# A change to a kernel

A Trainium2 kernel in Tile. Each change is traced through the code before it is run; then its result is given, and at the end why.

## The inputs

From the reference program:

~~~python
D_MODEL = 1024
BATCH = 1
SEQ = 256
DEPTH = 2
HEAD_DIM = 64
ROPE_THETA = 10000.0
A_Q_HEADS = 8
A_KV_HEADS = 2
A_WINDOW = 128
A_BLOCK = 128
B_Q_HEADS = 8
B_Q_RANK = 256
B_IDX_HEADS = 8
B_IDX_DIM = HEAD_DIM
B_TOPK_MAX = 256
B_QBLOCK = 128
C_HEADS = 16
C_BLOCK = 256
C_TOPK = 3
C_QCHUNK = 16
D_FF = 4 * D_MODEL
N_EVEN = (DEPTH + 1) // 2
N_ODD = DEPTH // 2
DN_ALPHA = (2 * DEPTH) ** 0.25
DN_BETA = (8 * DEPTH) ** -0.25
LN_EPS = 1e-5
RMS_EPS = 1e-6
AB_WIDTHS = (A_Q_HEADS * HEAD_DIM, A_KV_HEADS * HEAD_DIM, A_KV_HEADS * HEAD_DIM,
             B_Q_RANK, HEAD_DIM, HEAD_DIM, B_IDX_DIM, B_IDX_HEADS)
AB_IN_WIDTH = sum(AB_WIDTHS)
AB_MIX_WIDTH = (A_Q_HEADS + B_Q_HEADS) * HEAD_DIM
C_WIDTH = C_HEADS * HEAD_DIM
N_A_LAYERS = DEPTH // 2
N_B_LAYERS = DEPTH - N_A_LAYERS
HGRN_EXPAND = 128
HGRN_HEADS = D_MODEL // HGRN_EXPAND
HGRN_DK = HGRN_EXPAND
HGRN_DV = D_MODEL // HGRN_HEADS
HGRN_CHUNK = 64
MLA_HEADS = 16
MLA_NOPE = 128
MLA_ROPE = 64
MLA_V = 128
def setup_inputs(seed=0):
    out = dict(first_inputs(seed))
    for name, value in second_inputs(seed + 1).items():
        if name != "x":
            out[name + "_2"] = value
    return out
def setup_inputs(seed=0):
    import zlib
    import numpy as np
    out = dict(_drawn_inputs(seed))
    spreads = {}
    factors = {'ab_q_norm': 8.0,
     'ab_sinks': 6.295,
     'hgrn_norm_2': 3.351,
     'hgrn_g_norm_2': 4.693,
     'mla_norm_2': 8.0,
     'mla_q_norm_2': 8.0,
     'kv_in_norm_2': 8.0,
     'kv_norm_2': 8.0,
     'final_norm_2': 8.807,
     'mlp_norm_2': 4.258}
    for name, (base, spread) in spreads.items():
        noise = np.random.default_rng([zlib.crc32(name.encode()), seed]).standard_normal(out[name].shape)
        drawn = base * np.exp(spread * noise) if base else spread * noise
        out[name] = __import__('jax').numpy.asarray(drawn.astype(out[name].dtype))
    for name, factor in factors.items():
        out[name] = (out[name] * factor).astype(out[name].dtype)
    return out
~~~

## The kernel

This version passes the check below. Parts that the changes do not touch are left out, as marked.

~~~python
import math
from contextlib import ExitStack
import concourse.bass as bass
import concourse.tile as tile
from concourse import mybir
DT = mybir.dt
F32 = DT.float32
F32R = DT.float32r
BF16 = DT.bfloat16
U8 = DT.uint8
I32 = DT.int32
AF = mybir.ActivationFunctionType
ALU = mybir.AluOpType
AX = mybir.AxisListType
PSUM = bass.MemoryType.PSUM
D = 1024
KT = 8
ALPHA = 4.0 ** 0.25
LN_EPS = 1e-5
RMS_EPS = 1e-6
NEG = -1e30
FILL = -3e38
NTOP = 64
COLS = {}
# ... lines 25 to 36 stand in the diff
                  ("dup", 128)]:
    CST[_name] = (_n, _k)
    _n += _k
NCST = _n
NEARLY = CST["rope2"][0]
class Weights:
    def __init__(self, hi, lo, cuts):
        self.hi, self.lo, self.cuts = hi, lo, cuts
# ... lines 45 to 56 left out
        self.tiles, self.cut = tiles, cut
# ... lines 58 to 61 left out
class Stream:
    def __init__(self, kb, load_ahead):
        self.kb = kb
        self.items = []
        self.index = {}
# ... lines 67 to 71 left out
        self.raw = {}
        self.held, self.behind = (), ()
        self.extra = set()
    def hold(self, key, a, b, behind):
        i = self.index[key]
        self.held, self.behind = range(i + a, i + b), [x.ins if hasattr(x, "ins") else x for x in behind]
    def add(self, key, src, cols, cuts=None, gains=None, fn=None, step=512, f32=False, extra=False):
        self.index[key] = len(self.items)
        self.items.append((key, src, cols, gains, fn, step, cuts, f32))
        if extra:
            self.extra.add(key)
    def _load_to(self, i):
        kb = self.kb
        while self.nload <= min(i, len(self.items) - 1):
            key, src, cols = self.items[self.nload][:3]
# ... lines 87 to 93 left out
            raw = kb.pw.tile([128, 2048], F32, tag="raw", name=f"raw_{self.nload}", bufs=kb.RAW)
# ... lines 95 to 97 left out
    def _pieces(self, i):
        kb = self.kb
        nc = kb.nc
        key, src, cols, gains, fn, step, cuts, f32 = self.items[i]
        raw = self.raw.pop(i)
# ... lines 103 to 115 left out
        for a, b, g in gains:
            def pc(a=a, b=b, g=g):
                i, s = w.at(slice(a, b))
                if i == len(his):
                    pool, n = (kb.pw2, 2) if key in self.extra else (kb.pw, kb.HL)
                    his.append(pool.tile([128, kb.HW], F32R, tag="whi", name=kb.nm("whi"), bufs=n))
                    los.append(pool.tile([128, kb.HW], F32R, tag="wlo", name=kb.nm("wlo"), bufs=n))
                hi, lo = his[i][:, s], los[i][:, s]
                if g is None:
                    nc.scalar.activation(hi, raw[:, a:b], AF.Copy)
                    nc.vector.tensor_tensor(lo, raw[:, a:b], hi.bitcast(F32), op=ALU.subtract)
                else:
                    nc.scalar.activation(hi, raw[:, a:b], AF.Identity, scale=g)
                    nc.vector.scalar_tensor_tensor(lo, raw[:, a:b], g, hi.bitcast(F32),
                                                   op0=ALU.mult, op1=ALU.subtract)
# ... lines 131 to 151 left out
    def need(self, i):
        while self.nsplit <= i or (self.nsplit == i + 1 and self.queue):
            self.pump(1)
# ... lines 155 to 158 left out
class Kern:
    RAW = 4
    HW = 1024
# ... lines 162 to 170 left out
    def nm(self, s):
        self.uid += 1
        return f"{s}_{self.uid}"
    def ps(self, tag="scr", dtype=F32, shape=None):
        bufs = {"acc": 4, "scr": 2, "o": 2}[tag]
        return self.pp.tile([128, 512], dtype, tag=tag, name=self.nm(tag), bufs=bufs)
    def col(self, name, k=0, n=1):
        o, _ = COLS[name]
        return self.cols[:, o + k:o + k + n]
# ... lines 180 to 182 left out
        mm(ps, xh, wh, start=start, stop=False)
        mm(ps, xh, wl, start=False, stop=False)
        mm(ps, xl, wh, start=False, stop=stop)
# ... lines 186 to 193 left out
        mm(ps, wh, xh, start=start, stop=False)
        mm(ps, wh, xl, start=False, stop=False)
        mm(ps, wl, xh, start=False, stop=stop)
# ... lines 197 to 202 left out
    def small(self, n=1, tag=None, bufs=8):
        return self.psm.tile([128, n], F32, tag=tag or f"sm{n}", name=self.nm("sm"), bufs=bufs)
    def tm(self, name):
        return self.px.tile([128, 1024], F32, tag="tm", name=self.nm(name), bufs=8)
    def split_evac(self, hi, lo, ps, gain=None):
# ... lines 208 to 232 left out
            f = self.px.tile([128, 4, 128], F32, tag="w512", name=self.nm("aff"), bufs=4)
# ... lines 234 to 239 left out
    def setup(self):
        tc, nc, ctx, A = self.tc, self.nc, self.ctx, self.aps
        E = ctx.enter_context
        self.pc = E(tc.tile_pool(name="pc", bufs=1))
        self.pw = E(tc.tile_pool(name="pw", bufs=1))
        self.px = E(tc.tile_pool(name="px", bufs=1))
        self.psm = E(tc.tile_pool(name="psm", bufs=1))
        self.pp = E(tc.tile_pool(name="pp", bufs=1, space=PSUM))
        pc = self.pc
# ... lines 249 to 258 left out
        self.ident = c("ident")
# ... lines 260 to 263 left out
        self.sink = pc.tile([128, 8], F32, tag="sink", name="sink")
        self.mhalf = pc.tile([128, 8], F32, tag="mhalf", name="mhalf")
        nc.gpsimd.memset(self.mhalf, -0.5)
        self.ones = pc.tile([128, 128], F32, tag="ones", name="ones")
        nc.gpsimd.memset(self.ones, 1.0)
    def setup_late(self):
        nc, A, pc, c = self.nc, self.aps, self.pc, self.c
# ... lines 271 to 287 left out
    def rope1_tables(self):
        nc, pc = self.nc, self.pc
# ... lines 290 to 299 left out
        k = self.px.tile([128, 2, 32], F32, tag="rp", name="rk", bufs=6)
        nc.vector.tensor_scalar(k, ang, 1.0 / tp, MAGIC, op0=ALU.mult, op1=ALU.add)
        k2 = self.px.tile([128, 2, 32], F32, tag="rp", name="rk2", bufs=6)
        nc.vector.tensor_scalar(k2, k, -MAGIC, None, op0=ALU.add)
        r = ang
        for cc in (C1, C2, C3):
            r2 = self.px.tile([128, 2, 32], F32, tag="rp", name=self.nm("rr"), bufs=6)
# ... lines 307 to 309 left out
        rc = self.px.tile([128, 2, 2, 32], F32, tag="rpc", name="rc", bufs=1)
        nc.vector.tensor_scalar(rc[:, :, 1, :], r, PI, -PI, op0=ALU.min, op1=ALU.max)
        q = self.px.tile([128, 2, 32], F32, tag="rp", name="rq", bufs=6)
        nc.vector.tensor_scalar(q, r, math.pi / 2, None, op0=ALU.add)
        w = self.px.tile([128, 2, 32], F32, tag="rp", name="rw", bufs=6)
        nc.vector.tensor_scalar(w, q, math.pi, -tp, op0=ALU.is_gt, op1=ALU.mult)
        w2 = self.px.tile([128, 2, 32], F32, tag="rp", name="rw2", bufs=6)
        nc.vector.tensor_tensor(w2, q, w, op=ALU.add)
        nc.vector.tensor_scalar(rc[:, :, 0, :], w2, PI, -PI, op0=ALU.min, op1=ALU.max)
        sc = self.px.tile([128, 2, 2, 32], F32, tag="rpc2", name="sc", bufs=1)
        nc.scalar.activation(sc.rearrange("p a b c -> p (a b c)"), rc.rearrange("p a b c -> p (a b c)"), AF.Sin)
        tab = pc.tile([128, 2, 2, 2, 32], F32, tag="rtab", name="rtab")
# ... lines 322 to 328 left out
    def rope(self, out, src, nh, cos, sin):
        nc = self.nc
        a = self.px.tile([128, nh * 64], F32, tag="w512", name=self.nm("rpa"), bufs=4)
        b = self.px.tile([128, nh * 64], F32, tag="w512", name=self.nm("rpb"), bufs=4)
# ... lines 333 to 335 left out
        nc.vector.tensor_tensor(a3, s3, cos[:, None, :].to_broadcast([128, nh, 64]), op=ALU.mult)
        nc.vector.tensor_tensor(b3[:, :, 0:32], s3[:, :, 32:64],
                                sin[:, None, 0:32].to_broadcast([128, nh, 32]), op=ALU.mult)
        nc.vector.tensor_tensor(b3[:, :, 32:64], s3[:, :, 0:32],
                                sin[:, None, 32:64].to_broadcast([128, nh, 32]), op=ALU.mult)
        nc.vector.tensor_tensor(out, a, b, op=ALU.add)
    def ada_begin(self, i):
        acc = self.pc.tile([128, 24], F32, tag=f"adaacc{i}", name=f"adaacc{i}")
        mod = self.pc.tile([128, 24], F32, tag=f"adamod{i}", name=f"adamod{i}")
        return acc, mod
    def ada_piece(self, raw, j, acc, n):
        nc = self.nc
        def pc():
            junk = self.p1.tile([128, 1024], BF16, tag="junk", name=self.nm("junk"), bufs=1)
# ... lines 350 to 355 stand in the diff
        d = self.tm("diag").rearrange("p (a b) -> p a b", a=8)
        self.nc.gpsimd.tensor_tensor(d, self.ident[:, None, :].to_broadcast([128, 8, 128]),
                                     cols[:, :, None].to_broadcast([128, 8, 128]), op=ALU.mult)
        return d
    def bcast_diag(self, dst, d):
        nc = self.nc
        for g in range(2):
            p = self.ps("o")
            nc.tensor.matmul(p, self.ones, d[:, 4 * g:4 * g + 4, :].rearrange("p a b -> p (a b)"), start=True, stop=True)
            nc.scalar.activation(dst[:, g * 512:(g + 1) * 512], p, AF.Copy, scale=1.0 / ALPHA)
    def attn_scores(self, t, heads, qk, mask, scale, sink=None, norm_act=False):
        nc = self.nc
        nh = len(heads)
        nk = 512 // nh
        s = self.ps()
        nc.tensor.matmul(s, self.identb, mask, start=True, stop=False)
        ops = qk(heads, t, nk)
        for i, (j, n, q, k) in enumerate(ops):
            o = s[:, j * nk:(j + n) * nk]
            if n == 2:
                o = o.rearrange("p (a b) -> p a b", a=2)
            nc.tensor.matmul(o, q, k, start=False, stop=(i == len(ops) - 1))
        mx = self.small(nh, tag="mx")
        nc.vector.tensor_reduce(mx, s.rearrange("p (h k) -> p h k", h=nh), axis=AX.X, op=ALU.max)
        ng = self.small(nh, tag="ng")
        if sink is None:
            nc.vector.tensor_scalar(ng, mx, -scale, None, op0=ALU.mult)
        else:
            m = self.small(nh, tag="mxs")
            nc.vector.scalar_tensor_tensor(m, mx, scale, sink, op0=ALU.mult, op1=ALU.max)
            nc.vector.tensor_scalar(ng, m, -1.0, None, op0=ALU.mult)
        pt = self.pa.tile([128, 512], F32, tag="pt", name=self.nm("pt"), bufs=3)
        sm = self.small(nh, tag="sum")
        for j in range(nh):
            nc.scalar.activation(pt[:, j * nk:(j + 1) * nk], s[:, j * nk:(j + 1) * nk], AF.Exp,
                                 scale=scale, bias=ng[:, j:j + 1], accum_out=sm[:, j:j + 1])
        if sink is not None:
            e = self.small(nh, tag="es")
            nc.vector.tensor_tensor(e, sink, ng, op=ALU.add)
            es = self.small(nh, tag="es2")
            nc.scalar.activation(es, e, AF.Exp)
            sm2 = self.small(nh, tag="sum2")
            nc.vector.tensor_tensor(sm2, sm, es, op=ALU.add)
            sm = sm2
        rv = self.small(nh, tag="rv")
        nc.vector.reciprocal(rv, sm)
        for j in range(nh):
            sl = slice(j * nk, (j + 1) * nk)
            if norm_act:
                nc.scalar.activation(pt[:, sl], pt[:, sl], AF.Identity, scale=rv[:, j:j + 1])
            else:
                nc.vector.tensor_scalar(pt[:, sl], pt[:, sl], rv[:, j:j + 1], None, op0=ALU.mult)
        return pt
# ... lines 409 to 416 left out
    def attn_pv(self, t, heads, pT, v, o, split=True):
# ... lines 418 to 448 left out
            tmp = self.px.tile([128, 512], F32, tag="w512", name=self.nm("lnt"), bufs=4)
# ... lines 450 to 456 left out
        nm = self.small(1, tag="nm")
# ... lines 458 to 473 left out
                    nc.vector.tensor_tensor(gs, self.col("ln_g", 24, 8), self.col("hgrn_norm", 0, 8), op=ALU.mult)
                    nc.vector.tensor_tensor(gb, self.col("ln_b", 24, 8), self.col("hgrn_norm", 0, 8), op=ALU.mult)
# ... lines 476 to 508 left out
        nc.vector.tensor_tensor(s, self.col("ln_g", 8 * li, 8), mod[:, 8:16], op=ALU.mult)
        nc.vector.tensor_tensor(b, self.col("ln_b", 8 * li, 8), mod[:, 8:16], op=ALU.mult)
# ... lines 511 to 519 left out
    def mlp_items(self, name, extra=None):
        S, A = self.S, self.aps
# ... lines 522 to 528 left out
    def mlp(self, name, xT, hook=None, head=0):
        nc = self.nc
        xh, xl = xT
        acc = [[self.ps("acc") for _ in range(2)] for _ in range(2)]
# ... lines 533 to 543 left out
        if head:
# ... lines 545 to 552 left out
            for j in range(head):
                p = self.ps("o")
                for t in range(2):
# ... lines 556 to 559 left out
                    for ft in range(2):
                        nc.tensor.transpose(p[:, ft * 256 + t * 128:ft * 256 + t * 128 + 128],
                                            f[:, ft * 128:ft * 128 + 128], self.ident)
                hp[j] = p
        for j in range(16):
# ... lines 565 to 574 left out
            for ft in range(2):
                for kt in range(KT):
                    c = slice(kt * 256 + ft * 128, kt * 256 + ft * 128 + 128)
                    self.mmB(p[:, ft * 256:ft * 256 + 256], wt, c, xh[:, kt, :], xl[:, kt, :],
                             kt == 0, kt == KT - 1)
# ... lines 580 to 594 left out
        for j in (14, 15):
            wt = self.S.get((name, 2, j))
            for kt in range(2):
                parts.append((lambda t, j=j, kt=kt: tuple(a[:, kt * 256 + t * 128:kt * 256 + t * 128 + 128]
# ... lines 599 to 601 left out
    def mixer_ab(self, gate, early):
        nc, A, S = self.nc, self.aps, self.S
        acc0, mod0 = self.ada0
        for i in range(2):
            sl = slice(i * 512, i * 512 + 512)
            p = self.ps("o")
            nc.tensor.matmul(p, self.ones[0:1, :], self.crow[0:1, sl], start=True, stop=True)
# ... lines 609 to 614 stand in the diff
        cb = self.col("ada_b", 0, 96).rearrange("p (i w k) -> p i w k", i=4, w=3)
        nc.vector.tensor_copy(ab[:, :, 0, :], cb[:, :, 0, :])
        nc.vector.tensor_scalar(ab[:, :, 1:3, :].rearrange("p i w k -> p i (w k)"),
                                cb[:, :, 1:3, :].rearrange("p i w k -> p i (w k)"), 1.0, None, op0=ALU.add)
        m2 = mod0.rearrange("p (w k) -> p w k", w=3)
        a2 = acc0.rearrange("p (w k) -> p w k", w=3)
        b2 = self.adab[:, 0:24].rearrange("p (w k) -> p w k", w=3)
        xT = self.px.tile([128, KT, 256], F32, tag="xTh", name="hT", bufs=1)
        for kt in range(KT):
            if kt == 0:
                self.xtok = []
                for t in range(2):
                    x = self.tm("xt")
                    nc.sync.dma_start(x, A["x"][t * 128:(t + 1) * 128, :])
                    self.xtok.append(x)
                p0 = [self.ps("acc"), self.ps("acc")]
            if kt % 2 == 0:
                xp = self.ps("o")
                for k in range(2):
                    for t in range(2):
                        nc.tensor.transpose(xp[:, k * 256 + t * 128:k * 256 + t * 128 + 128],
                                            self.xtok[t][:, (kt + k) * 128:(kt + k) * 128 + 128], self.ident)
            S.need(S.index[("ada00", kt)])
            nc.vector.tensor_tensor(m2[:, 0:2, kt], a2[:, 0:2, kt], b2[:, 0:2, kt], op=ALU.add)
            nc.scalar.activation(xT[:, kt, :], xp[:, (kt % 2) * 256:(kt % 2) * 256 + 256], AF.Identity,
                                 scale=mod0[:, 8 + kt:9 + kt], bias=mod0[:, kt:kt + 1])
            if kt % 4 == 0:
                wt = S.get(("abin", 0, kt // 4))
            for t in range(2):
                k = kt % 4
                self.mm(p0[t][:, :456], (xT[:, kt, t * 128:t * 128 + 128],), wt, slice(k * 456, k * 456 + 456),
                        kt == 0, kt == KT - 1)
        cqT = self.pa.tile([128, 2, 256], F32, tag="cqT", name="cqT", bufs=1)
        kd, iw, bv, av, akd = [], [], [], [], []
        pT = self.ps("o")
        for t in range(2):
            p = p0[t]
            sq = self.px.tile([128, 256], F32, tag="sqj", name=self.nm("sqj"), bufs=2)
            ss = self.small(1, tag="ss")
            nc.scalar.activation(sq, p[:, 0:256], AF.Square, accum_out=ss)
            rs = self.small(1, tag="rs")
            self.rsqrt(rs, ss, 1.0 / 256, RMS_EPS)
            cn = self.pa.tile([128, 256], F32, tag="cn", name=self.nm("cn"), bufs=2)
            nc.vector.tensor_scalar(cn, p[:, 0:256], rs, None, op0=ALU.mult)
            for kt in range(2):
                nc.tensor.transpose(pT[:, kt * 256 + t * 128:kt * 256 + t * 128 + 128],
                                    cn[:, kt * 128:kt * 128 + 128], self.ident)
        for kt in range(2):
            nc.scalar.activation(cqT[:, kt, :], pT[:, kt * 256:kt * 256 + 256], AF.Identity,
                                 scale=self.col("ab_q_norm", kt))
# ... lines 665 to 668 left out
                p = self.ps(("acc", "scr")[nb])
# ... lines 670 to 720 left out
        self.sel_last = [None, None]
        def index_scores(t):
            nk = 128 * (t + 1)
            nh = 512 // nk
            sc = self.pa.tile([128, 256], F32, tag="isc", name=self.nm("isc"), bufs=2)
            for u in range(8 // nh):
# ... lines 727 to 731 left out
                rl = self.pa.tile([128, 512], F32, tag="pT", name=self.nm("rl"), bufs=2)
# ... lines 733 to 742 left out
        def select(t, sc):
# ... lines 744 to 746 left out
            for r in range(NTOP // 8):
                m8 = self.small(8, tag="m8")
                nc.vector.max(m8, w[:, :nk])
                if r < NTOP // 8 - 1:
                    w2 = self.pa.tile([128, 256], F32, tag="mr", name=self.nm("mr"), bufs=2)
# ... lines 752 to 754 left out
            gt = self.pa.tile([128, 256], F32, tag="sel", name=self.nm("gt"), bufs=4)
            cnt = self.small(1, tag="cnt")
            nc.vector.tensor_scalar(gt[:, :nk], sc[:, :nk], thr, 0.0, op0=ALU.is_gt, op1=ALU.add, accum_out=cnt)
            eq = self.pa.tile([128, 256], F32, tag="sel", name=self.nm("eq"), bufs=4)
            nc.vector.tensor_scalar(eq[:, :nk], sc[:, :nk], thr, None, op0=ALU.is_equal)
            cum = self.pa.tile([128, 256], F32, tag="sel", name=self.nm("cum"), bufs=4)
            nc.vector.tensor_tensor_scan(cum[:, :nk], eq[:, :nk], self.zero[:, :nk], 0.0, op0=ALU.add, op1=ALU.add)
            rem = self.small(1, tag="rem")
# ... lines 763 to 765 left out
            s4 = eq
            nc.vector.tensor_scalar(s4[:, :nk], gt[:, :nk], -1.0, -NEG, op0=ALU.add, op1=ALU.mult)
            nc.vector.tensor_tensor(s4[:, nk - 128:nk], s4[:, nk - 128:nk], self.c("lower"), op=ALU.add)
            mk = self.pa.tile([128, 512], BF16, tag="smask", name=self.nm("smask"), bufs=2)
            self.sel_last[t] = nc.vector.tensor_copy(mk.rearrange("p (h k) -> p h k", k=nk),
                                  s4[:, None, :nk].to_broadcast([128, 512 // nk, nk]))
            smask[t] = mk
        oT = {}
# ... lines 774 to 780 stand in the diff
                self.attn_pv(t, heads, pT, v,
                             lambda h: op[0][half(h), (h // 2) * 128:(h // 2) * 128 + 128])
                if heads[-1] == 7:
                    ts = slice(t * 128, t * 128 + 128)
                    p3 = op[0].rearrange("p (a b) -> p a b", a=4)
                    if base == 1:
                        if base not in oT:
                            oT[base] = [self.px.tile([128, 4, 256], F32R, tag="tm", name=self.nm("oT"), bufs=8)
                                        for _ in range(2)]
                        self.split_evac(oT[base][0][:, :, ts], oT[base][1][:, :, ts], p3)
                    else:
                        if base not in oT:
                            oT[base] = [self.px.tile([128, 4, 256], F32, tag="tm", name=self.nm("oT"), bufs=8)]
                        nc.scalar.activation(oT[base][0][:, :, ts], p3, AF.Copy)
                    done(t)
            return s1, s2
        def units(qT, kT, kidx, mask, v, base, done, sink=None):
            def qk(hs, t, nk):
# ... lines 799 to 801 left out
            for t in range(2):
                nh = 4 if t == 0 else 2
                op = [None]
                for u in range(8 // nh):
                    hs = list(range(u * nh, u * nh + nh))
                    us.append(unit(t, hs, qk, mask[t], 0.125, v, op, base, done,
                                   None if sink is None else self.sink[:, hs[0]:hs[0] + nh]))
            return us
        sc = [index_scores(t) for t in range(2)]
        pq = [self.ps("acc"), self.ps("acc")]
        for c in range(2):
            wt = S.get(("abin", 1, c))
            for t in range(2):
                for k in range(4):
                    x = slice(t * 128, t * 128 + 128)
                    q = 4 * c + k
                    self.mm(pq[t], (xT[:, q, x],), wt, slice(k * 512, k * 512 + 512),
# ... lines 819 to 828 stand in the diff
        def window():
            wt = S.get(("abin", 2, 0))
            pk = self.ps("acc")
            for t in range(2):
                for q in range(KT):
                    x = slice(t * 128, t * 128 + 128)
                    self.mm(pk[:, t * 256:t * 256 + 256], (xT[:, q, x],), wt,
                            slice(q * 256, q * 256 + 256), q == 0, q == KT - 1)
            for t in range(2):
                akd.append(rope_keys(t, pk[:, t * 256:t * 256 + 128], "akd"))
                v_ = self.pa.tile([128, 128], F32, tag="av", name=self.nm("av"), bufs=2)
                nc.scalar.activation(v_, pk[:, t * 256 + 128:t * 256 + 256], AF.Copy)
                av.append(v_)
            keysT(akd, kTa)
            ropeT(pq, aqT, "aq")
        def out_proj(base):
            parts = []
            for kt in range(4):
                if kt % 2 == 0:
                    wt = S.get(("about", 2 * base + kt // 2))
                parts.append((lambda t, kt=kt: tuple(o[:, kt, t * 128:t * 128 + 128] for o in oT[base]), wt, kt % 2))
# ... lines 850 to 855 left out
                            acc[tt][nb] = self.ps("acc")
                        c = slice(k * 1024 + nb * 512, k * 1024 + nb * 512 + 512)
                        self.mm(acc[tt][nb], lhs(tt), wt, c, i == 0, False)
        cm = lambda m: m.rearrange("p a b c -> p (a b c)")
        ua = units(aqT, kTa, lambda h: h // 4, [self.m_c0.rearrange("p a b -> p (a b)"), cm(self.m_w1)],
                   lambda h, b: av[b][:, (h // 4) * 64:(h // 4) * 64 + 64], 0, lambda t: None, sink=self.sink)
        ub = units(bqT, kTb, lambda h: 0, [lambda: smask[0], lambda: smask[1]],
                   lambda h, b: bv[b][:, 0:64], 1, lambda t: None)
# ... lines 864 to 872 stand in the diff
                out_proj(0)
                early(acc)
        self.attention(ub + ua, hook=hook)
        hook(12)
        return acc
    def mixer_c(self, xT, hook=None):
        nc, S = self.nc, self.S
# ... lines 880 to 882 left out
        for i in range(2):
            k = self.pa.tile([128, 2, 2, 256], F32, tag=f"ckT{i}", name=f"ckT{i}")
            nc.gpsimd.memset(k[0:64, :, 1, :], 0.0)
            nc.gpsimd.memset(k[64:128, :, 0, :], 0.0)
            ckT.append(k)
        def half(h):
            return slice(64 * (h % 2), 64 * (h % 2) + 64)
        def project(g):
            qkp = [self.ps("acc"), self.ps("acc")]
            vp = self.ps("acc")
            def qk(c, t, wt):
                for k in range(4):
# ... lines 895 to 897 left out
                    self.mmA(qkp[t], xh[:, kt, x], xl[:, kt, x], wt, w, kt == 0, kt == KT - 1)
            def val(t, wt):
                for kt in range(KT):
                    x = slice(t * 128, t * 128 + 128)
                    w = slice(kt * 256, kt * 256 + 256)
                    self.mmA(vp[:, t * 256:t * 256 + 256], xh[:, kt, x], xl[:, kt, x], wt, w,
                             kt == 0, kt == KT - 1)
            if g == 0:
                ws = [S.get(("cqk", g, c)) for c in range(2)]
                for c in range(2):
                    qk(c, 0, ws[c])
                wv = S.get(("cv", g))
                val(0, wv)
                for c in range(2):
                    qk(c, 1, ws[c])
                val(1, wv)
            else:
                for c in range(2):
                    wt = S.get(("cqk", g, c))
                    for t in range(2):
                        qk(c, t, wt)
# ... lines 919 to 921 left out
            v = self.pa.tile([128, 512], F32, tag="cvs", name=self.nm("cvs"), bufs=2)
# ... lines 923 to 938 left out
        def units(g, qT, kT, v):
            op = [None]
            def qk(hs, t, nk):
# ... lines 942 to 969 left out
        acc = [[self.ps("acc") for _ in range(2)] for _ in range(2)]
# ... lines 971 to 1006 left out
    def add_resid(self, acc, h, t, scale=None):
# ... lines 1008 to 1031 left out
        nc, S = self.nc, self.S
# ... lines 1033 to 1054 left out
            vp = [self.ps("acc"), self.ps("acc")]
# ... lines 1056 to 1080 left out
        acc = [[None, None], [None, None]]
# ... lines 1082 to 1189 left out
                            acc[t][nb] = self.ps("acc")
# ... lines 1191 to 1209 left out
        self.tail(acc, [(lambda t, k=k: tuple(a[:, k * 256 + t * 128:k * 256 + t * 128 + 128] for a in (yh, yl)), wt, k)
                        for k in range(2)], False)
        return acc
    def mixer_mla(self, xT, rstd):
        nc, S = self.nc, self.S
        xh, xl = xT
        pa = self.pa
        lat = [self.ps("acc"), self.ps("acc")]
# ... lines 1218 to 1226 left out
        kp = self.ps("acc")
        for kt in range(KT):
# ... lines 1229 to 1256 left out
                qp = self.ps("acc")
# ... lines 1258 to 1261 left out
                r = self.px.tile([128, 512], F32, tag="w512", name=self.nm("mqr"), bufs=4)
# ... lines 1263 to 1286 left out
                p = self.ps("acc")
# ... lines 1288 to 1301 left out
                    p = self.ps("acc")
# ... lines 1303 to 1311 left out
        def qk(hs, t, nk):
# ... lines 1313 to 1319 left out
        acc = [[None, None], [None, None]]
        scale = 192.0 ** -0.5
# ... lines 1322 to 1335 left out
                            acc[t][nb] = self.ps("acc")
                        c = slice(k * 1024 + nb * 512, k * 1024 + nb * 512 + 512)
                        self.mm(acc[t][nb], lhs(t), wt, c, g == 0 and i == 0, False)
        def mk(g, t, hs):
            def s1():
                m = (self.m_c0.rearrange("p a b -> p (a b)"), self.m_c1.rearrange("p a b c -> p (a b c)"))[t]
                return self.attn_scores(t, hs, qk, m, scale)
            def s2(pT):
                if hs[0] % 4 == 0:
                    state["o"] = self.ps("o")
                    mo = self.px.tile([128, 2, 512], F32R, tag="tm", name=self.nm("mo"), bufs=8)
# ... lines 1347 to 1366 left out
    def schedule_items(self):
        S, A = self.S, self.aps
        self.adas = [self.ada_begin(i) for i in range(4)]
        self.ada0 = self.adas[0]
        acc0, mod0 = self.ada0
        for kt in range(KT):
            def fn(raw, kt=kt):
                return [self.ada_piece(raw, 0, acc0, kt), self.ada_piece(raw, 1, acc0, 8 + kt)]
            S.add(("ada00", kt), A["ada"][kt], 2048, fn=fn)
            if kt % 4 == 0:
                S.add(("abin", 0, kt // 4), A["ab_in0"][kt // 4], 1824, f32=True)
        S.add("uq", A["ab_uq"], 2048, f32=True)
# ... lines 1379 to 1391 stand in the diff
                if j < 8:
                    ps = [self.ada_piece(raw, 0, acc, j), self.ada_piece(raw, 1, acc, 8 + j)]
                else:
                    ps = [self.ada_piece(raw, q, acc, 16 + 2 * (j - 8) + q) for q in range(2)]
                if j == 7:
                    ps.append(lambda: self.ada_bias(mod, acc, i, 0, 16))
                if j == 11:
                    ps.append(lambda: self.ada_bias(mod, acc, i, 16, 24))
                return ps
# ... lines 1401 to 1410 stand in the diff
            ex.setdefault(n + 1 if n < 4 else n - 2, []).append(lambda i=i, j=j: ada(i, j))
        self.mlp_items("m0", ex)
        for g in range(4):
            for c in range(2):
                S.add(("cqk", g, c), A["c_qk"][2 * g + c], 2048)
            S.add(("cv", g), A["c_v"][g], 2048)
            for j in (2 * g, 2 * g + 1):
                ada(3, j)
        for g in range(4):
            S.add(("cout", g), A["c_w_out"][g], 2048)
        ex = {j + 2: [lambda j=j: ada(3, 8 + j)] for j in range(4)}
        self.mlp_items("m1", ex)
        def hi(nb):
            for c in range(2):
                S.add(("hi", nb, c), A["h_i"][2 * nb + c], 2048)
        def hq(pr):
            S.add(("hqf", 2 * pr), A["h_qf"][2 * pr], 2048)
            S.add(("hqf", 2 * pr + 1), A["h_qf"][2 * pr + 1], 2048)
        def hg(pr):
            S.add(("hg", pr), A["h_g"][pr], 2048)
        def ho(pr):
            S.add(("ho", pr), A["h_o"][pr], 2048)
# ... lines 1433 to 1443 left out
        for c in range(2):
            g = []
            for k in range(4):
                kt = 4 * c + k
                g.append((k * 512, k * 512 + 256, self.col("kv_in_norm", kt)))
                g.append((k * 512 + 256, k * 512 + 512, self.col("mla_norm", kt)))
            S.add(("lat", c), A["lat"][c], 2048, gains=g)
        S.add("krope", A["krope"], 1024,
              gains=[(k * 128, k * 128 + 128, self.col("kv_in_norm", k)) for k in range(8)])
        S.add("uqr", A["uq_r"], 2048)
        for c in range(2):
            S.add(("uqn", c), A["uq_n"][c], 2048)
            S.add(("uk", c), A["uk"][c], 2048)
            S.add(("uv", c), A["uv"][c], 2048)
        for j in range(8):
            S.add(("mo", j), A["mla_o"][j], 2048)
        self.mlp_items("m3")
    def build(self):
        nc, tc = self.nc, self.tc
        self.setup()
        self.S = Stream(self, self.LA)
        self.schedule_items()
        S = self.S
        with ExitStack() as blk1:
            self.p1 = blk1.enter_context(tc.tile_pool(name="p1", bufs=1))
            self.csil = self.p1.tile([128, 1024], F32, tag="csil", name="csil")
            gate = self.p1.tile([128, 1024], F32, tag="gate", name="gate", bufs=1)
            with tc.tile_pool(name="pab", bufs=1) as self.pa:
# ... lines 1472 to 1478 left out
            for li in range(4):
# ... lines 1480 to 1492 left out
                gate = self.p1.tile([128, 1024], F32, tag="gate", name=self.nm("gate"), bufs=1)
# ... lines 1494 to 1500 left out
                if li == 1:
                    with tc.tile_pool(name="pcx", bufs=1) as self.pa:
                        acc = self.mixer_c(xT, gate_in)
                else:
# ... lines 1505 to 1511 left out
                    with tc.tile_pool(name="pml", bufs=1) as self.pm, tc.tile_pool(name="pw2", bufs=1) as self.pw2:
# ... lines 1513 to 1515 left out
        with tc.tile_pool(name="phg", bufs=1) as self.pa:
            acc = self.mixer_hgrn(xT, r1)
        h, xT, r1, r2 = self.resid_step(acc, h, None, (self.col("mlp_norm", 0, 8),))
        with tc.tile_pool(name="pml2", bufs=1) as self.pm, tc.tile_pool(name="pw3", bufs=1) as self.pw2:
            acc = self.mlp("m2", xT)
        h, xT, r1, r2 = self.resid_step(acc, h, r2, None)
        with tc.tile_pool(name="pmla", bufs=1) as self.pa:
            acc = self.mixer_mla(xT, r1)
        h, xT, r1, r2 = self.resid_step(acc, h, None, (self.col("mlp_norm", 8, 8),))
        with tc.tile_pool(name="pml3", bufs=1) as self.pm, tc.tile_pool(name="pw4", bufs=1) as self.pw2:
            fg = self.pm.tile([128, 1024], F32, tag="fg", name="fg")
            R = self.aps["rows"]
            nc.gpsimd.dma_start(fg, R[ROWS["final"]:ROWS["final"] + 1, :].to_broadcast([128, 1024]))
            acc = self.mlp("m3", xT)
            for t in range(2):
                self.fin(t)
                o = self.tm("h")
                ss = self.small(2, tag="ss2")
                for nb in range(2):
# ... lines 1535 to 1537 left out
                    j = self.px.tile([128, 512], F32, tag="w512", name=self.nm("lnt"), bufs=4)
                    nc.scalar.activation(j, o[:, sl], AF.Square, accum_out=ss[:, nb:nb + 1])
                s1 = self.small(1, tag="ss")
                nc.vector.tensor_tensor(s1, ss[:, 0:1], ss[:, 1:2], op=ALU.add)
                rs = self.small(1, tag="rs")
                self.rsqrt(rs, s1, 1.0 / D, RMS_EPS)
# ... lines 1544 to 1551 left out
def layout(inp):
# ... lines 1553 to 1555 left out
    def colv(v):
        return np.ascontiguousarray(v.reshape(-1, 128).T)
    def kchunk(w, per, n):
        K, N = w.shape
        return w.reshape(K // (128 * per), per, 128, N).transpose(0, 2, 1, 3).reshape(-1, 128, per * N)
    def nchunk(w, n):
        K, N = w.shape
        return w.reshape(K // 128, 128, N // n, n).transpose(2, 1, 0, 3).reshape(N // n, 128, K // 128 * n)
    def nkchunk(w, n, per):
        K, N = w.shape
        x = w.reshape(K // (128 * per), per, 128, N // n, n).transpose(3, 0, 2, 1, 4)
        return x.reshape(-1, 128, per * n)
    o = {}
    ada_b = a["ada_b"].reshape(4, 3072)
    cols = [np.concatenate([colv(ada_b[i]) for i in range(4)], 1),
            np.concatenate([colv(v) for v in a["ln_g"].reshape(4, D)], 1),
# ... lines 1572 to 1578 stand in the diff
    rows[1:5] = a["ln_g"].reshape(4, D)
# ... lines 1580 to 1585 stand in the diff
    o["pos"] = a["positions"][0].reshape(2, 128).T
    ada = []
# ... lines 1588 to 1597 stand in the diff
    aq, ak, av, cq, bk, bv, bik, biw = np.split(w, b[:-1], axis=1)
    o["ab_in0"] = kchunk(np.concatenate([cq, bk, bik, bv, biw], 1), 4, 456)
    o["ab_in1"] = kchunk(aq, 4, 512)
    o["ab_in2"] = kchunk(np.concatenate([ak, av], 1), 8, 256)[0]
    o["ab_uq"] = kchunk(np.concatenate([a["ab_w_uq"][0], a["ab_w_uiq"][0]], 1), 2, 1024)[0]
    o["ab_w_out"] = kchunk(a["ab_w_out"][0], 2, 1024)
    w = a["c_w_in"][0]
    qk = np.concatenate([np.concatenate([w[:, g * 256:g * 256 + 256], w[:, D + g * 256:D + g * 256 + 256]], 1)
                         for g in range(4)], 1)
    o["c_qk"] = nkchunk(qk, 512, 4)
    o["c_v"] = nchunk(w[:, 2 * D:], 256)
# ... lines 1609 to 1625 left out
    uq = a["mla_w_uq_2"][0].reshape(256, 16, 192)
    o["uq_r"] = kchunk(uq[:, :, 128:].reshape(256, 1024), 2, 1024)[0]
    o["uq_n"] = np.stack([kchunk(uq[:, 8 * c:8 * c + 8, :128].reshape(256, 1024), 2, 1024)[0] for c in range(2)])
# ... lines 1629 to 1636 left out
    put("ident", np.eye(128))
# ... lines 1638 to 1644 left out
    put("rope2", np.stack([cos, sin], 1).reshape(2, 128, 2, 64).transpose(1, 0, 2, 3).reshape(128, 256))
# ... lines 1646 to 1657 left out
def kernel(**inputs):
# ... lines 1659 to 1664 left out
    for name, arr in host.items():
        arrays[f"in_{name}_dram"] = arr
        aps[name] = nc.dram_tensor(f"in_{name}_dram", arr.shape, mybir.dt.from_np(arr.dtype), kind="ExternalInput").ap()
# ... lines 1668 to 1672 left out
~~~

## The check

Each version is built for the chip and then run in the instruction-level simulator with its race detector on. The run must end, and the outputs must be finite and agree with the reference within bounds. A version can fail by a data race, a semaphore race, a deadlock, NaN or inf, wrong values, a read of memory that it has not written, or a refusal by the build. The simulator fills memory that was never written with NaN and refuses most reads of bytes that still belong to an earlier tile. Tile gives a tile its slot at its first write; tiles of one tag take their slots in the order in which the code first writes them, while other ready work may be reordered; a deadlock over slots is found when the kernel is built.

## Change 1, to the kernel above

~~~diff
--- before.py
+++ after.py
@@ -25,12 +25,12 @@
 _n = 0
 for _name, _k in [("ada_b", 96), ("ln_g", 32), ("ln_b", 32), ("hgrn_norm", 8), ("lb0", 8), ("lb1", 8),
                   ("mlp_norm", 16), ("kv_in_norm", 8), ("mla_norm", 8), ("kv_norm", 2), ("mla_q_norm", 2),
-                  ("ab_q_norm", 2), ("g_norm", 1)]:
+                  ("ab_q_norm", 2), ("g_norm", 1), ("c", 8)]:
     COLS[_name] = (_n, _k)
     _n += _k
 NCOLS = _n
-ROWS = {"c": 0, "ln_g": 1, "ln_b": 5, "final": 9, "sinks": 10}
-NROWS = 11
+ROWS = {"c": 0, "ln_g": 1, "ln_b": 5, "final": 9, "sinks": 10, "gate_b": 11}
+NROWS = 12
 CST = {}
 _n = 0
 for _name, _k in [("ident", 128), ("inv", 32), ("lower", 128), ("upper", 128), ("rope2", 256), ("rope2T", 256),
@@ -350,6 +350,33 @@
             nc.vector.scalar_tensor_tensor(junk, raw[:, j * 1024:(j + 1) * 1024], 1.0, self.csil,
                                            op0=ALU.mult, op1=ALU.mult, accum_out=acc[:, n:n + 1])
         return pc
+    def ada_products(self, raw, ps, kt, o, n):
+        def pc():
+            for g in range(4):
+                self.nc.tensor.matmul(ps()[32 * g:32 * g + 32, 0:n], self.ccol[:, kt, :],
+                                      raw[:, o + g * n:o + g * n + n], start=kt == 0, stop=kt == KT - 1)
+        return pc
+    def ada_gate(self, ps, gate):
+        nc = self.nc
+        row = self.pa.tile([128, 256], F32, tag="grow", name="grow", bufs=1)
+        nc.vector.scalar_tensor_tensor(row, ps[:, 0:256], 1.0, self.gate_b, op0=ALU.add, op1=ALU.add)
+        for h in range(2):
+            p = self.ps("o")
+            for q in range(2):
+                g = 32 * (2 * h + q)
+                nc.tensor.matmul(p[:, q * 256:q * 256 + 256], self.ident[:, g:g + 1].to_broadcast([128, 128]),
+                                 row, start=True, stop=True)
+            nc.scalar.activation(gate[:, h * 512:h * 512 + 512], p, AF.Copy, scale=1.0 / ALPHA)
+    def ada_cols(self, ps, mod, i):
+        nc = self.nc
+        row = self.px.tile([128, 512], F32, tag="w512", name=self.nm("arow"), bufs=4)
+        nc.scalar.activation(row, ps, AF.Copy)
+        p = self.ps("o")
+        for j in range(4):
+            nc.tensor.transpose(p[:, j * 128:j * 128 + 128], row[:, j * 128:j * 128 + 128], self.ident)
+        v = lambda a: a.rearrange("p (g j) -> p j g", g=4)
+        nc.vector.tensor_tensor(v(mod[:, 0:16]), p.rearrange("p (j g r) -> p j g r", j=4, g=4)[:, :, :, 0],
+                                v(self.adab[:, 24 * i:24 * i + 16]), op=ALU.add)
     def ada_bias(self, mod, acc, i, a, b):
         self.nc.vector.tensor_tensor(mod[:, a:b], acc[:, a:b], self.adab[:, 24 * i + a:24 * i + b], op=ALU.add)
     def diag(self, cols):
@@ -609,6 +636,15 @@
             e = self.px.tile([128, 512], F32, tag="w512", name=self.nm("ce"), bufs=4)
             nc.scalar.activation(e, p, AF.Sigmoid)
             nc.vector.tensor_tensor(self.csil[:, sl], p, e, op=ALU.mult)
+        e = self.small(8, tag="csg")
+        nc.scalar.activation(e, self.col("c", 0, 8), AF.Sigmoid)
+        self.ccol = self.pa.tile([128, KT, 32], F32, tag="ccol", name="ccol")
+        nc.gpsimd.tensor_tensor(self.ccol, self.col("c", 0, 8)[:, :, None].to_broadcast([128, KT, 32]),
+                                e[:, :, None].to_broadcast([128, KT, 32]), op=ALU.mult)
+        self.gate_b = self.pa.tile([128, 256], F32, tag="gate_b", name="gate_b")
+        for g in range(4):
+            nc.sync.dma_start(self.gate_b[32 * g:32 * g + 32, :],
+                              A["rows"][ROWS["gate_b"]:ROWS["gate_b"] + 1, 256 * g:256 * g + 256].to_broadcast([32, 256]))
         self.setup_late()
         self.adab = self.pc.tile([128, 96], F32, tag="adab", name="adab")
         ab = self.adab.rearrange("p (i w k) -> p i w k", i=4, w=3)
@@ -774,7 +810,7 @@
         def unit(t, heads, qk, mask, scale, v, op, base, done, sink=None):
             def s1():
                 m = mask() if callable(mask) else mask
-                return self.attn_scores(t, heads, qk, m, scale, sink, True)
+                return self.attn_scores(t, heads, qk, m, scale, sink)
             def s2(pT):
                 if heads[0] == 0:
                     op[0] = self.ps("o")
@@ -819,10 +855,11 @@
                              q == 0, q == KT - 1)
         qTs = self.px.tile([128, KT, 256], F32, tag="xTl", name="qTs", bufs=1)
         bqT = ropeT(bqp, qTs[:, 4:8, :], "bq")
+        S.need(S.index["ada00g", 3])
         self.cst_late()
         for t in range(2):
             select(t, sc[t])
-        S.hold(("ada00g", 0), 0, 16, [self.sel_last[1]])
+        S.hold(("about", 2), 0, 4, [self.sel_last[1]])
         acc = [[None, None], [None, None]]
         kTa = self.px.tile([128, 2, 2, 256], F32, tag="tm", name="kTa", bufs=8)
         aqT = qTs[:, 0:4, :]
@@ -864,9 +901,12 @@
         def hook(i):
             if i == 0:
                 window()
+                S.need(S.index["ada", 1, 7])
+            if i == 3:
+                self.ada_gate(self.astrip["gate0"], gate)
+            if i == 7:
+                self.ada_cols(self.astrip["ada1"], self.adas[1][1], 1)
             if i == 11:
-                S.need(S.index["ada00g", 3])
-                self.bcast_diag(gate, self.diag(mod0[:, 16:24]))
                 self.load_gb(0)
             if i == 12:
                 out_proj(1)
@@ -1379,13 +1419,21 @@
         for c in range(2):
             S.add(("abin", 1, c), A["ab_in1"][c], 2048, f32=True)
         S.add(("abin", 2, 0), A["ab_in2"], 2048, f32=True)
+        def strips(key):
+            def ps():
+                if key not in self.astrip:
+                    self.astrip[key] = self.ps("acc")
+                return self.astrip[key]
+            return ps
+        self.astrip = {}
         def gate0(j):
             def fn(raw):
-                ps = [self.ada_piece(raw, q, acc0, 16 + 2 * j + q) for q in range(2)]
-                if j == 3:
-                    ps.append(lambda: self.ada_bias(mod0, acc0, 0, 16, 24))
-                return ps
+                return [self.ada_products(raw, strips("gate0"), 2 * j + q, 1024 * q, 256) for q in range(2)]
             S.add(("ada00g", j), A["ada"][8 + j], 2048, fn=fn)
+        def ada1(kt):
+            def fn(raw):
+                return [self.ada_products(raw, strips("ada1"), kt, 0, 512)]
+            S.add(("ada", 1, kt), A["ada"][12 + kt], 2048, fn=fn)
         def ada(i, j):
             acc, mod = self.adas[i]
             def fn(raw):
@@ -1401,10 +1449,10 @@
             S.add(("ada", i, j), A["ada"][12 * i + j], 2048, fn=fn)
         for j in range(4):
             gate0(j)
+        for kt in range(KT):
+            ada1(kt)
         for j in range(4):
             S.add(("about", (j + 2) % 4), A["ab_w_out"][(j + 2) % 4], 2048, f32=j >= 2)
-            ada(1, 2 * j)
-            ada(1, 2 * j + 1)
         ex = {}
         order = [(1, j) for j in range(8, 12)] + [(2, j) for j in range(12)]
         for n, (i, j) in enumerate(order):
@@ -1572,7 +1620,7 @@
             np.concatenate([colv(v) for v in a["ln_b"].reshape(4, D)], 1),
             colv(a["hgrn_norm_2"][0]), colv(a["hgrn_lb_logits_2"][0]), colv(a["hgrn_lb_logits_2"][1]),
             colv(a["mlp_norm_2"].reshape(-1)), colv(a["kv_in_norm_2"]), colv(a["mla_norm_2"][0]),
-            colv(a["kv_norm_2"]), colv(a["mla_q_norm_2"][0]), colv(a["ab_q_norm"][0]), colv(a["hgrn_g_norm_2"][0])]
+            colv(a["kv_norm_2"]), colv(a["mla_q_norm_2"][0]), colv(a["ab_q_norm"][0]), colv(a["hgrn_g_norm_2"][0]), colv(a["c"][0])]
     o["cols"] = np.concatenate(cols, 1)
     rows = np.zeros((NROWS, D), f32)
     rows[0] = a["c"][0]
@@ -1580,6 +1628,7 @@
     rows[5:9] = a["ln_b"].reshape(4, D)
     rows[9] = a["final_norm_2"]
     rows[10, :8] = a["ab_sinks"][0]
+    rows[11] = ada_b[0, 2 * D:]
     o["rows"] = rows
     x = a["x"][0]
     o["x"] = x
@@ -1588,10 +1637,13 @@
     for l in range(2):
         for s in range(2):
             w = a["ada_w"][l, s].T.reshape(3, KT, 128, D)
+            k = a["ada_w"][l, s].reshape(KT, 128, 3 * D)
             for kt in range(KT):
-                ada.append(w[0:2, kt].transpose(1, 0, 2).reshape(128, 2 * D))
+                ada.append(k[kt, :, 0:2 * D] if (l, s) == (0, 1) else
+                           w[0:2, kt].transpose(1, 0, 2).reshape(128, 2 * D))
             for j in range(4):
-                ada.append(w[2, 2 * j:2 * j + 2].transpose(1, 0, 2).reshape(128, 2 * D))
+                ada.append(k[2 * j:2 * j + 2, :, 2 * D:].transpose(1, 0, 2).reshape(128, 2 * D) if (l, s) == (0, 0)
+                           else w[2, 2 * j:2 * j + 2].transpose(1, 0, 2).reshape(128, 2 * D))
     o["ada"] = np.stack(ada)
     w = a["ab_w_in"][0]
     b = np.cumsum([512, 128, 128, 256, 64, 64, 64, 8])
~~~

### Trace

1. The hunks, in order.
- `COLS` gains `"c"` (8 columns); `ROWS` gains `"gate_b"` = 11, `NROWS` 12.
- New `ada_products` (matmuls into 32-partition strips of an `acc` tile), `ada_gate` (`pa` tag `grow`, PSUM tag `o`), `ada_cols` (`w512`, `o`, writes `mod[:, 0:16]`).
- `mixer_ab`: small `csg`, `ccol` [128, 8, 32] and `gate_b` [128, 256] in `pa`, four DMAs.
- `unit.s1` drops `norm_act=True`.
- `S.need(S.index["ada00g", 3])` moves ahead of `cst_late`; the hold moves to `("about", 2)`, 0 to 4.
- `hook`: need of `("ada", 1, 7)` at 0, `ada_gate` at 3, `ada_cols` at 7; `bcast_diag` and `diag` leave 11.
- `schedule_items`: `strips`, new `gate0`, new `ada1`; each strip set takes one `acc` tile.
- The eight `("ada", 1, kt)` items move ahead of the `about` items.
- `layout`: three hunks fill the `c` columns, `rows[11]` and the contraction-major `ada` chunks.

2. Host data. `colv(a["c"][0])` is [128, 8], appended last, as `("c", 8)` is last in `COLS`; column kt holds `c[kt*128 + p]`. `k = ada_w.reshape(KT, 128, 3*D)` puts input feature kt·128+p on partition p. For (0, 0), chunk 8+j holds kt = 2j, 2j+1 of the gate columns at offsets 0 and 1024, which is `2*j+q, 1024*q`. For (0, 1), chunk 12+kt holds columns 0:2048, read as `A["ada"][12 + kt]`. Indices agree.

3. `ccol` = c · sigmoid(c), repeated 32 times, written on GpSimd from SBUF operands only. It is written before the kt loop's first `S.need`, so ahead of every `ada_products` piece in code order. Its readers are forced by the needs inside `mixer_ab`, while `pab` is open.

4. `ada_products` by hand. Gate, n = 256: kt 0, g 0 writes partitions 0:32, columns 0:256 from `raw[:, 0:256]`; g 3 writes 96:128 from 768:1024; kt 7 (j 3, q 1), g 3 reads 1792:2048. For ada1, n = 512: g 3 reads 1536:2048, output 512 fp32, one bank. Do four `start=True` groups in one bank clear each other's bits? The Trainium skill, "PSUM — Partial Sum Buffer", states that a first matmul clears bits only over the quadrants it writes and that groups in different quadrants of a bank are independent. Each strip is exactly one quadrant, M = 32. Both operands start at partition 0, so all four use one row tile, and output starts 0/32/64/96 are the column positions. The sums are intact.

5. `ada_gate`. `row[32g + r, c]` = product + 1.0 + `gate_b`, with `gate_b` strip g loaded from `rows[11, 256g:256g+256]`, all 128 partitions written by the four DMAs. One input is PSUM, one SBUF, which is legal. The old path gave acc + bias + 1 through `adab`, scaled by 1/ALPHA; the new terms match. The stationary operand `ident[:, g]` broadcast gives out[m, c] = row[g, c], with g = 0, 32, 64, 96 for gate columns 0:256 up to 768:1024. The second `start=True` into `p` clears bits, not data, and nothing accumulates afterwards. A zero-step stationary operand: whether the build accepts it, the Trainium skill does not say; this stays open.

6. `ada_cols`. Output feature f = 512g + 128j + p. After the transposes `p[p, 128j + 32g + r]` = `row[32g + r, 128j + p]`. The view `(j g r)` with r = 0 selects it. The `mod` column is f / 128 = 4g + j, and `v` reads `(g j)` with g = 4, so column 4g + j. Example: g 2, j 1 is column 9, scale feature 1152 − 1024 = 128, kt 1. `adab[:, 24:40]` gets the same view and holds bias and bias + 1. `mod1[:, 16:24]` still comes from `ada(1, 8..11)`, whose j == 11 bias reads only `acc[:, 16:24]`; the unwritten `acc1[:, 0:16]` is no longer read, because `ada(1, 7)` is gone.

7. The `acc` tag has 4 slots. Do the two new tiles fit? First writes in code order around the change, `bqp` aside: strip `gate0`, `pq[0]`, `pq[1]`, `pk`, strip `ada1`, then four `out_proj` tiles.
- `pq` is written in the `("abin", 1, c)` loop and last read by `ropeT(pq, aqT, "aq")`, the last line of `window`. Live: 2, `gate0` not counted.
- `bqp` and the tile of line 669 come before `pq`; `bqp` is read by `ropeT(bqp, ...)` before the new need, so those slots free without waiting on later code.
- `gate0` strip: written by the end of the moved need, read at hook 3. Live: 3.
- `pk`: written in `window` at hook 0, read by `rope_keys` and the `av` copies there. Live: 4.
- `ada1` strip: the fifth.

8. Where does the first `ada1` write fall? Item order is `("abin", 2, 0)`, `ada00g` 0..3, `("ada", 1, 0..7)`. `need(i)` loops `while self.nsplit <= i or (self.nsplit == i + 1 and self.queue)`, so it stops once `ada00g` 3 is emitted. Between that line and `window` the printed code has `cst_late`, `select`, `hold` and `units`, with no stream call. `S.get(("abin", 2, 0))` asks for an item already behind the split point. If the first `ada1` write follows `pk`'s first write, it waits for `pk` or `pq` to free; both free inside `window`, which needs nothing from `ada1`. No cycle. If a look-ahead emitted it before `pk`, the live set would be `pq`×2, `gate0`, `ada1`; `pk` would still get a slot only from `pq` or `gate0`. The readers of `pq` need no `pk` data, but `ropeT` shares rotating tags with `rope_keys`, so a cycle through `pq` would be possible. `get`, `pump` and `attention` are left out; the printed lines place the need after `window()`.

9. Later slots. `gate0` frees at hook 3, `ada1` at hook 7, both before hook 12 where `out_proj(1)` takes four `acc` tiles. On the `o` tag (2 slots), a unit's `op[0]` holds one from head 0 to head 7. `ada_gate`'s two tiles and `ada_cols`' one each take the other in turn, each released by its own copy or add, which depends on no later unit.

10. `raw` has 4 slots. `ada00g` and `ada1` items release theirs after TensorE matmuls. An `ada1` matmul blocked on an `acc` slot holds its `raw`, but `window` needs only `("abin", 2, 0)`, loaded earlier. The held items are now the four `about` items (i to i+3), of which only `about` 2 and 3, not `f32`, have pieces to place behind `sel_last[1]`, which depends on none of them; they are first used at hook 12. The removed `diag` took a `tm` tile and a GpSimd-to-TensorE wait with it, and nothing else read that tile.

11. `norm_act` False scales `pt` in place on VectorE by `rv[:, j]`, full overlap, same values. Tile orders it after the `reciprocal`.

12. Space: `pa` grows by 1024 + 1024 + 1024 = 3072 bytes per partition, `csg` 8 × 32 bytes, `cols` 32 bytes. The total cannot be formed from the printed lines. No PSUM tag grows.

13. Weighing. No printed line produces a fault: values agree, every new read has a writer, and slot counts peak at four. Open risks, in order: an `acc` deadlock if unseen look-ahead emits `ada1` before `pk`, a refusal of the zero-step stationary operand or the partition-96 strip, and SBUF space. The riskiest new access is the `ada1` strip as fifth `acc` tile, closed by `S.need(S.index["ada", 1, 7])` standing after `window()`. The forecast is a pass.

Verdict before the run: it passes the check (chance of passing: 62 in 100).

### Result

The version passed the check. It also gave the right result on a Trainium2 chip.

## Why change 1 passed

A near version failed with a data race:

~~~text
PsumBankConflict: PSUM bank conflict (core 0): PE WRITE(o_196_850) and the earlier PE WRITE(o_196_850) both use PSUM bank 1, partitions 0-31, and nothing orders them: the earlier instruction is PE instruction #197 and engine PE is only synchronized with PE instructions through #185. PSUM collision: two Tensor Engine matmuls from different row tiles (stationary operands at SBUF partitions 0 and 32, tiling mode 32x128) write the same PSUM bank quadrant (partitions 0-127 and 0-127) without ordering. The PE array runs different row tiles of one tiling mode concurrently; on trn2 this is NRT error 1004 (PSUM_COLLISION) at 4 or more fp32 columns per matmul and silently wrong sums at 1-2 columns.
[cut]
~~~

From that version to this one:

~~~diff
--- before.py
+++ after.py
@@ -365,6 +365,6 @@
             for q in range(2):
                 g = 32 * (2 * h + q)
-                nc.tensor.matmul(p[:, q * 256:q * 256 + 256], self.ones[g:g + 1, :], row[g:g + 1, :],
-                                 start=True, stop=True)
+                nc.tensor.matmul(p[:, q * 256:q * 256 + 256], self.ident[:, g:g + 1].to_broadcast([128, 128]),
+                                 row, start=True, stop=True)
             nc.scalar.activation(gate[:, h * 512:h * 512 + 512], p, AF.Copy, scale=1.0 / ALPHA)
     def ada_cols(self, ps, mod, i):
~~~

The change holds because each group of new matmuls that shares a PSUM bank stays on one row tile. The most fragile place is `ada_gate`, where two matmuls write the halves `p[:, q * 256:q * 256 + 256]` of one `o` tile, a single bank, on all 128 partitions.

The near version used `self.ones[g:g + 1, :]` and `row[g:g + 1, :]`. For h = 0, g is 0 and then 32, which matches the message: "stationary operands at SBUF partitions 0 and 32, tiling mode 32x128", both writing `o_196_850` in bank 1 with nothing ordering them. The rule stands in the message and in the Trainium skill, "PSUM — Partial Sum Buffer": different row tiles must not write one bank at the same time, and program order on TensorE does not separate them. The two agree.

The passing line picks the row with `self.ident[:, g:g + 1].to_broadcast([128, 128])` against the whole `row`. Both operands span 128 partitions from partition 0, so both matmuls use the same row tile and complete in program order. The result is still `row[g, c]`.

The strips of `ada_products` differ only in column tile and write disjoint quadrants, which that page allows. The run on the chip gave the right result.

The trace in hindsight. The forecast was right. Steps 4 to 8 carried it: disjoint quadrants, matching indices, and `S.need(S.index["ada", 1, 7])` after `window()`. Step 4 tested row tiles for `ada_products`, but step 5 checked the values, the written-bits and the zero-step operand of the two matmuls into `p` and never asked about row tiles there, the fault the near version shows. Steps 7, 8 and 9 rested on left-out lines (`get`, `pump`, `attention`, `ropeT`); only step 8 said so, and only of the first three. The result settles the open doubts of step 13: no `acc` deadlock, the zero-step stationary operand and the partition-96 strip build and work on the chip, and SBUF fits.

To carry over. When a change puts several matmuls into one PSUM tile, compare the start partitions of their SBUF operands: slices at different multiples of 32 are different row tiles and, in one tiling mode, must not write the same bank quadrant unordered. Operands that all start at partition 0 and span 128 partitions stay on one row tile.
